# A change to a kernel

A Trainium2 kernel in Tile. Each change is traced through the code before it is run; then its result is given, and at the end why.

## The inputs

From the reference program:

~~~python
D_MODEL = 1024
BATCH = 1
SEQ = 512
DEPTH = 4
N_MIXERS = 4
N_A = (DEPTH + 3) // 4
N_B = (DEPTH + 2) // 4
N_C = (DEPTH + 1) // 4
N_D = DEPTH // 4
HEAD_DIM = 64
NORM_EPS = 1e-5
FFN_HIDDEN = ((8 * D_MODEL + 3 * 256 - 1) // (3 * 256)) * 256
RW_HEADS = D_MODEL // HEAD_DIM
RW_N = HEAD_DIM
RW_DECAY_LORA = 64
RW_AAA_LORA = 64
RW_GATE_LORA = 128
RW_GN_EPS = 64e-5
SW_Q_HEADS = 16
SW_KV_HEADS = 2
SW_GROUP = SW_Q_HEADS // SW_KV_HEADS
SW_WINDOW = 128
SW_BLOCK = 128
ROPE_THETA = 10000.0
SG_CHUNK = 128
SG_WIDTH = 2 * D_MODEL
SG_GROUPS = 16
SG_GROUP_DIM = SG_WIDTH // SG_GROUPS
GLA_HEADS = 4
GLA_DK = D_MODEL // 2
GLA_DV = D_MODEL
GLA_HK = GLA_DK // GLA_HEADS
GLA_HV = GLA_DV // GLA_HEADS
GLA_GATE_LORA = 16
GLA_TAU = 16.0
GLA_CHUNK = 64
kernel_name = 'hybrid_interleaved_rwkv7_swa_sgu_gla'
~~~

The reference program's inputs, by name, type and shape:

~~~text
x: float32 [1, 512, 1024]
positions: int32 [1, 512]
norm_mix: float32 [4, 1024]
norm_ffn: float32 [4, 1024]
ffn_w_in: float32 [4, 1024, 5632]
ffn_w_out: float32 [4, 2816, 1024]
norm_final: float32 [1024]
rw_mu: float32 [1, 6, 1024]
rw_w_rkv: float32 [1, 3, 1024, 1024]
rw_w0: float32 [1, 1024]
rw_w1: float32 [1, 1024, 64]
rw_w2: float32 [1, 64, 1024]
rw_a0: float32 [1, 1024]
rw_a1: float32 [1, 1024, 64]
rw_a2: float32 [1, 64, 1024]
rw_g1: float32 [1, 1024, 128]
rw_g2: float32 [1, 128, 1024]
rw_k_k: float32 [1, 1024]
rw_k_a: float32 [1, 1024]
rw_r_k: float32 [1, 16, 64]
rw_gn_g: float32 [1, 1024]
rw_gn_b: float32 [1, 1024]
rw_w_o: float32 [1, 1024, 1024]
sw_w_qkv: float32 [1, 1024, 1280]
sw_b_qkv: float32 [1, 1280]
sw_sinks: float32 [1, 16]
sw_w_o: float32 [1, 1024, 1024]
sw_b_o: float32 [1, 1024]
sg_w_in: float32 [1, 1024, 4096]
sg_b_in: float32 [1, 4096]
sg_ln_g: float32 [1, 2048]
sg_ln_b: float32 [1, 2048]
sg_w_s: float32 [1, 16, 128, 128]
sg_b_s: float32 [1, 16, 128]
sg_w_o: float32 [1, 2048, 1024]
sg_b_o: float32 [1, 1024]
gla_w_in: float32 [1, 1024, 3088]
gla_w_a2: float32 [1, 16, 512]
gla_b_a: float32 [1, 512]
gla_gn_g: float32 [1, 1024]
gla_w_o: float32 [1, 1024, 1024]
~~~

## The kernel

This version passes the check below. Parts that the changes do not touch are left out, as marked.

~~~python
import bisect
import math
import re
from contextlib import ExitStack
import concourse.bass as bass
import concourse.tile as tile
from concourse import mybir
F32 = mybir.dt.float32
F32R = mybir.dt.float32r
I32 = mybir.dt.int32
AF = mybir.ActivationFunctionType
ALU = mybir.AluOpType
AX = mybir.AxisListType
PSUM = bass.MemoryType.PSUM
P = 128
S = 512
D = 1024
KT = D // P
HID = 2816
HT = HID // P
NB = S // P
# ... lines 22 to 63 left out
        self.buf, self.dims, self.p0, self.lo, self.steps = buf, dims, p0, lo, steps
# ... lines 65 to 80 left out
        dims, p0, lo = [], self.p0, self.lo
# ... lines 82 to 91 left out
    def rearrange(self, pattern, **sizes):
        left, right = [[g.strip("()").split() for g in re.findall(r"\([^)]*\)|\S+", x)] for x in pattern.split("->")]
        at = {}
        for g, (n, s) in zip(left, self.dims):
            known = math.prod(sizes.get(w, 1) for w in g)
            for w in reversed(g):
                m = sizes[w] if w in sizes else n // known
                at[w] = (m, s)
                s *= m
        dims = []
        for g in right:
            n, s = at[g[-1]]
            for w in reversed(g[:-1]):
                assert at[w][0] == 1 or at[w][1] == n * s, pattern
                n *= at[w][0]
            dims.append((n, s))
        return self.derive(dims, lambda t: t.rearrange(pattern, **sizes))
# ... lines 109 to 159 left out
    def tile(self, shape, dtype, name):
        b = Buf(self, shape, dtype, name)
        self.bufs_made.append(b)
        dims, s = [], 1
        for n in reversed(shape[1:]):
            dims.insert(0, (n, s))
            s *= n
        return View(b, [(shape[0], 0)] + dims, 0, 0, ())
class Op:
    __slots__ = ("i", "eng", "call", "deps", "outs", "wait", "cost", "lat", "table", "bufs", "ready", "end", "done", "columns", "form", "turn")
# ... lines 170 to 174 left out
class Program:
# ... lines 176 to 181 left out
        self.tensor, self.vector, self.scalar = Engine(self, "PE", nc.tensor), Engine(self, "DVE", nc.vector), Engine(self, "ACT", nc.scalar)
        self.gpsimd, self.sync = Engine(self, "POOL", nc.gpsimd), Engine(self, "SP", nc.sync)
        self.cold, self.warm, self.fills, self.form = 0.0, None, 0, (P, P, 0, 0)
# ... lines 185 to 187 left out
    def add(self, eng, call, cost, lat):
# ... lines 189 to 201 left out
    def record(self, eng, what, args, kw):
# ... lines 203 to 219 left out
        for v, w in [(v, False) for v in reads] + [(v, True) for v in writes]:
# ... lines 221 to 225 left out
            p0, p1, lo, hi = v.box()
            keep = []
# ... lines 228 to 241 left out
        columns = sum(v.free() == 1 and v is not views[0] and n > 1 for v in views)
# ... lines 243 to 263 left out
    def run(self):
# ... lines 265 to 284 left out
        while order < n:
# ... lines 286 to 293 left out
            for e, lst in avail.items():
                cand, floor = None, None
                for _, i, op in lst:
# ... lines 297 to 314 left out
                    elif s < floor:
# ... lines 316 to 324 left out
            if e == "PE" and self.warm and op.ready > 0.0:
                now["PE"] = self.keep_warm(now["PE"], s, work)
                if now["PE"] > s or self.ahead_of_cold(now, s, op, work):
                    continue
            avail[e].remove((op.turn, i, op))
            if op.table and op.table != table and not (table and op.table in ALSO.get(table, ())):
                table = op.table
            cost = op.cost
# ... lines 333 to 339 stand in the diff
                if work.get(tick - 1, 0.0) < self.BUSY:
                    self.cold += cost
                    cost *= 2
                self.count(work, self.TICK, s, cost, op.columns)
            end = s + cost
            now[e] = end
            fin = end + op.lat
            if op.lat == 2000.0:
# ... lines 348 to 361 left out
            for o in op.outs:
                raw = o.deps[op]
                if o.eng == e and e == "PE" or o.eng == "":
                    t = end
                elif o.eng == e:
                    t = (fin if raw else end) if op.lat != 2000.0 else fin
                else:
                    t = fin if raw else (end + self.SEM if op.lat != 2000.0 else fin)
# ... lines 370 to 376 left out
    def keep_warm(self, now, s, work):
# ... lines 378 to 382 left out
        while True:
            c = 224.0 + (self.TURN if self.form[:2] != (P, P) else 0.0)
# ... lines 385 to 389 left out
            self.form = P, P, 0, 0
# ... lines 391 to 397 left out
    def ahead_of_cold(self, now, s, op, work):
# ... lines 399 to 410 left out
        for _ in range(n):
            cost = 224.0 + (self.TURN if self.form[:2] != (P, P) else 0.0)
            if work.get(int(t // self.TICK) - 1, 0.0) < self.BUSY:
                cost *= 2
            self.form = P, P, 0, 0
# ... lines 416 to 433 left out
        part = min(1.0, ((n + 1) * span - t) / cost)
# ... lines 435 to 444 left out
class K:
    def __init__(self, prog, d, es):
# ... lines 447 to 450 left out
        self.ps = self.pool("ps", 8, space=PSUM)
        nc, c = self.nc, self.const
        self.ident = c.tile([P, P], F32, name="ident")
# ... lines 454 to 456 left out
            t, i = self.ps.tile_pool.tile([P, S], F32, name="ps")[:, :P], self.ident.real()
# ... lines 458 to 472 left out
    def weight_pools(self, raw, part, es=None, **kw):
        self.wr = self.pool("wr", raw, es, **kw)
        self.wh = self.pool("wh", part, es, **kw)
        self.wl = self.pool("wl", part, es, **kw)
# ... lines 477 to 486 left out
    def load_cols(self):
        nc = self.nc
        vec = self.const.tile([P, 2 * P], F32, name="vec")
        for t in range(2):
            raw = self.sm.tile([P, P], F32, name="vraw")
# ... lines 492 to 499 left out
    def slot(self, dt=F32):
        return self.big.tile([P, S], dt, name="slot")
# ... lines 502 to 507 left out
    def bank(self):
        return self.ps.tile([P, S], F32, name="ps")
    def weights(self, view, nk, n, pool=False):
        nc = self.nc
        raw = self.wr.tile([P, 1024], F32, name="wraw")
        hi = self.wh.tile([P, 1024], F32R, name="whi")
        lo = self.wl.tile([P, 1024], F32R, name="wlo")
        m = nk * n
        dst = raw[:, :m]
        nc.sync.dma_start(dst if len(view.shape) == 2 else dst.rearrange("p (k n) -> p k n", k=nk), view)
        nc.scalar.copy(hi[:, :m], raw[:, :m])
        (nc.gpsimd if pool else nc.vector).tensor_sub(lo[:, :m], raw[:, :m], hi[:, :m])
        r = lambda t: t[:, :m].rearrange("p (k n) -> p k n", k=nk)
        return r(hi), r(lo)
    def split(self, src, hi, lo):
        self.nc.scalar.copy(hi, src)
        self.nc.vector.tensor_sub(lo, src, hi)
    def mm3(self, out, ah, al, bh, bl, start, stop):
        mm = self.nc.tensor.matmul
        mm(out, ah, bh, start=start, stop=False, skip_group_check=True)
        mm(out, ah, bl, start=False, stop=False, skip_group_check=True)
        mm(out, al, bh, start=False, stop=stop, skip_group_check=True)
    def gemm(self, w, x, evac, ncol=P):
        ps = self.bank()
        hi, lo = self.weights(w, KT, ncol)
# ... lines 533 to 539 left out
    def gemm_tok(self, w, c0, x, evac, late=False):
        ps = [self.bank() for _ in range(NB)]
        v = w.rearrange("(k p) n -> p k n", p=P)
        ks = self.order(x)
        runs = [ks[i:i + 2] for i in range(0, len(ks), 2)]
# ... lines 545 to 548 left out
        for run in runs:
            parts = [(r, self.weights(v[:, r[0]:r[0] + 2, c0:c0 + S], 2, S)) for r in run]
            for b in range(NB):
                t = slice(b * P, (b + 1) * P)
                for r, (hi, lo) in parts:
                    for j, k in enumerate(r):
                        xh, xl = x[k]
# ... lines 556 to 562 left out
    def finish(self, half, nh):
# ... lines 564 to 566 left out
        for b in bs:
            sq = self.slot()
# ... lines 569 to 575 left out
        for u in range(2):
# ... lines 577 to 584 left out
            for j in range(2):
# ... lines 586 to 593 left out
                xh, xl = self.nx[k]
# ... lines 595 to 597 left out
    def parts(self, ts):
        out = []
        for t in ts:
            n = t.shape[-1]
            hi, lo = self.pair()
# ... lines 603 to 628 left out
    def rcol(self, b0=0, b1=NB):
        nc = self.nc
        ms, col = [self.sm.tile([P, NB], F32, name=n)[:, :b1 - b0] for n in ("ms", "rcol")]
# ... lines 632 to 656 left out
    def rstd(self, ms=None):
        nc = self.nc
        if ms is None:
            col = self.rcol()
        else:
            col = self.sm.tile([P, NB], F32, name="rcol")
            self.rsqrt(col, ms)
        ps = self.bank()
# ... lines 665 to 682 left out
    def add_row(self, ap):
        for nh in range(2):
            row = self.row(ap[:, nh * S:(nh + 1) * S])
# ... lines 686 to 688 left out
    def ffn(self, i, g_next):
        nc, d = self.nc, self.d
        col = self.rcol()
# ... lines 692 to 696 left out
        for n, part in enumerate(PARTS):
# ... lines 698 to 711 left out
        at = {v: k for k, v in self.LEFT.items()}
# ... lines 713 to 720 left out
        for name, ps in self.seven(w, S, x, nsub, apart=last and self.kind == 'final'):
# ... lines 722 to 728 left out
    def seven(self, w, W, x, nsub=4, rows=False, apart=False):
# ... lines 730 to 732 left out
        def load(q):
            t = []
            for k, n in us:
                raw = self.wr.tile([P, 1024], F32, name="wraw")[:, :n * W]
# ... lines 737 to 739 left out
        def add(a, q):
            for (k, n), t in zip(us, a):
                nc.gpsimd.dma_start(t, w[q][:, k * W:(k + n) * W], accum_op=ALU.add)
        def mm(key, ps, raw, first, last):
            xs = x(key)
            for u, (k0, n) in enumerate(us):
                hi = self.wh.tile([P, 1024], F32R, name="whi")[:, :n * W]
                lo = self.wl.tile([P, 1024], F32R, name="wlo")[:, :n * W]
                self.split(raw[u], hi, lo)
                if rows:
                    for j in range(W // P):
                        for k in range(n):
                            xh, xl = xs[(k0 + k) // 2]
# ... lines 753 to 803 left out
    def hidden(self, w, W, x, col, neg, gs, kh):
        nc = self.nc
        got, gate = {}, {}
        def copy(ps):
            e = [self.slot()[:, :W] for _ in range(2)]
            for b in range(2):
                nc.scalar.copy(e[b], ps[b])
            return e
        def give(up, half):
# ... lines 813 to 815 left out
            for j0 in range(0, W // P, 2):
                ps = self.bank()
                n = min(2, W // P - j0)
                for j in range(n):
                    for b in range(2):
                        nc.tensor.transpose(ps[:, (j * 2 + b) * P:(j * 2 + b + 1) * P], up[b][:, (j0 + j) * P:(j0 + j + 1) * P], self.ident)
                t = self.more()[:, :n * 256]
                nc.scalar.copy(t, ps[:, :n * 256])
                gs.setdefault((kh, half), []).append(t)
        for name, ps in self.seven(w, W, x):
            if name in ('m1', 'm5'):
                got[name] = copy(ps)
            elif name == 'm2':
                gate[0] = got['m1']
                for b in range(2):
                    nc.vector.tensor_add(gate[0][b], ps[b], gate[0][b])
                    nc.scalar.activation(gate[0][b], gate[0][b], AF.Silu, scale=col[:, b:b + 1])
            elif name == 'm3':
# ... lines 834 to 836 left out
            elif name == 'm6':
# ... lines 838 to 840 left out
            elif name == 'm7':
                for b in range(2):
                    nc.vector.tensor_add(got['m5'][b], ps[b], got['m5'][b])
            else:
                gate[1] = [self.slot()[:, :W] for _ in range(2)]
                for b in range(2):
                    nc.scalar.activation(gate[1][b], ps[b], AF.Silu, scale=col[:, b + 2:b + 3])
                give(got['m5'], 1)
            yield
    def out_proj(self, w, x, last=True):
        for nh in range(2):
            c = slice(nh * S, nh * S + S)
# ... lines 853 to 857 left out
    def rope_tables(self):
# ... lines 859 to 868 left out
        for nm, off in (("cos", 0.25), ("sin", 0.0)):
            n = self.slot()
            nc.vector.tensor_scalar(n, ang, 0.15915494309189535, off, op0=ALU.mult, op1=ALU.add)
            nc.vector.tensor_scalar(n, n, magic, None, op0=ALU.add)
            nc.vector.tensor_scalar(n, n, magic, off, op0=ALU.subtract, op1=ALU.subtract)
            r = self.slot()
            nc.vector.scalar_tensor_tensor(r, n, -6.28125, ang, op0=ALU.mult, op1=ALU.add)
            nc.vector.scalar_tensor_tensor(r, n, -0.0019350051879882812, r, op0=ALU.mult, op1=ALU.add)
            nc.vector.scalar_tensor_tensor(r, n, -3.0199159819567e-07, r, op0=ALU.mult, op1=ALU.add)
# ... lines 878 to 882 left out
            nc.vector.tensor_scalar(sin[q * 32:(q + 1) * 32, :], sin[q * 32:(q + 1) * 32, :], -1.0, None, op0=ALU.mult)
        return cos, sin
    def rwkv(self, g, g_next, slots):
        nc, d = self.nc, self.d
        ex, inner, early, wide, tall = [ExitStack() for _ in range(5)]
        keepers = self.pool("rk", 16, ex)
        self.rw = self.pool("rw", 1, inner)
        one = lambda name, dt=F32, w=S: self.rw.tile([P, w], dt, name=name)
# ... lines 891 to 897 stand in the diff
        xq, tp = self.pool("xq", 8, tall), self.pool("tp", 3, tall)
        hn = self.h
        ms = self.token_squares()
        v = self.v = self.load_cols()
# ... lines 902 to 918 stand in the diff
            ps = self.bank()
# ... lines 920 to 925 stand in the diff
            nc.sync.dma_start(hn[k], d['x_t'][k * P:(k + 1) * P, :])
            nc.vector.scalar_tensor_tensor(hn[k], hn[k], g(k), rbc if k else near, op0=ALU.mult, op1=ALU.mult)
            b = xq.tile([P, S], F32, name="xx")
            nc.vector.tensor_sub(b[:, 1:], hn[k][:, :S - 1], hn[k][:, 1:])
            nc.vector.tensor_scalar(b[:, 0:1], hn[k][:, 0:1], -1.0, None, op0=ALU.mult)
            xx.append(b)
            hi, lo = self.weights(d['rw_w_k'][k * P:(k + 1) * P, :], 1, D)
            x = mixed(2, k)
            for n in range(KT):
                c = slice(n * P, (n + 1) * P)
                self.mm3(ps[n], hi[:, 0, c], lo[:, 0, c], *x, k == 0, k == KT - 1)
# ... lines 937 to 964 stand in the diff
        tall.close()
        cp = self.pool("cp", 1, early)
        mk = cp.tile([P, 7 * 64 + 1], F32, name="mk")
        nc.sync.dma_start(mk, d['rw_masks'])
        m = lambda j: mk[:, j * 64:(j + 1) * 64]
        self.mk = dict(prod=mk[:, :2 * P], low=(m(4), m(5)), b16=m(6), even=mk[:, 7 * 64:])
        ka1 = cp.tile([P, KT], F32, name="ka1")
        for p in range(KT):
            nc.vector.tensor_scalar(ka1[:, p:p + 1], v['rw_k_a'](p), -1.0, 1.0, op0=ALU.mult, op1=ALU.add)
# ... lines 974 to 978 left out
        self.pl["et"] = self.pl["mt"] = xp
        def ahead(n):
            cs = slice(n * 256, n * 256 + 256)
            wa, g2 = lp.tile([P, 256], F32, name="wa"), lp.tile([P, 256], F32, name="g2")
            nc.sync.dma_start(wa[:64], d['rw_w2'][0][:, cs])
            nc.sync.dma_start(wa[64:], d['rw_a2'][0][:, cs])
            nc.sync.dma_start(g2, d['rw_g2'][0][:, cs])
            half = slice((n % 2) * 256, (n % 2) * 256 + 256)
            sb = dict(n=n, pairs=(2 * n, 2 * n + 1), cs=cs, wa=wa, g2=g2, v=[vt[b][n // 2][:, half] for b in range(NB)])
            subs.append(sb)
            self.rwkv_prepare(sb, rf, kf, twa, keep, sel, rs, ka1)
# ... lines 990 to 994 left out
        def centre(t, m, ps):
            heads = lambda a: a.rearrange("p (h c) -> p h c", h=8)
            nc.scalar.copy(t, ps)
            nc.vector.tensor_reduce(m, heads(t), axis=AX.X, op=ALU.add)
            nc.vector.tensor_scalar(m, m, 1.0 / 64, None, op0=ALU.mult)
            nc.vector.tensor_sub(heads(t), heads(t), m.unsqueeze(2).to_broadcast([P, 8, 64]))
# ... lines 1001 to 1023 left out
    def rwkv_out_proj(self, oo, k0, k1):
        nc = self.nc
        W = 256
        for n in range(D // W):
            c = slice(n * W, (n + 1) * W)
            ps = [self.bank() for _ in range(2)]
            for k in range(k0, k1, 2):
                raw, hi, lo = self.part("et"), self.part("et", F32R), self.part("et", F32R)
                nc.sync.dma_start(raw.rearrange("p (k n) -> p k n", k=2), self.d['rw_w_o'][k * P:(k + 2) * P, c].rearrange("(k p) n -> p k n", p=P))
                nc.scalar.copy(hi, raw)
                nc.vector.tensor_sub(lo, raw, hi)
                for b in range(NB):
                    o, t = ps[b // 2][:, (b % 2) * W:(b % 2 + 1) * W], slice(b * P, (b + 1) * P)
                    for j in range(2):
                        r = slice(j * W, (j + 1) * W)
                        xh, xl = oo[k + j]
                        self.mm3(o, xh[:, t], xl[:, t], hi[:, r], lo[:, r], k + j == k0 and b % 2 == 0, k + j == k1 - 1)
            for b in range(NB):
                nc.vector.tensor_add(self.h[b][:, c], ps[b // 2][:, (b % 2) * W:(b % 2 + 1) * W], self.h[b][:, c])
    def part(self, name, dt=F32, w=S):
        p = self.pl[name]
        return p.tile([P, w], dt, name="slot" if p is self.big else name)
    def rwkv_prepare(self, sb, rf, kf, twa, keep, sel, rs, ka1):
        nc, v = self.nc, self.v
        C, G = 64, 2
        NC = S // C
        DEC = math.exp(-0.5)
        col = lambda j: slice(j * P, (j + 1) * P)
        sb['pend'] = pend = self.sm.tile([P, G, NC], F32, name="pend")
        sb['bonus'] = bonus = self.sm.tile([P, NB, G, 2], F32, name="bonus")
        sb['qk'], sb['kb'], sb['kn'] = [], [], []
        rs3 = rs.rearrange("p (b j) -> p b j", b=NB)
        ew = []
        for i, p in enumerate(sb['pairs']):
            sw, a = self.part("ew"), self.part("ew")
            ew.append((sw, a))
            for t, q, nm in ((sw, slice(0, 64), 'rw_w0'), (a, slice(64, P), 'rw_a0')):
                ps = self.bank()
                nc.tensor.matmul(ps, sb['wa'][q, col(i)], twa[q], start=True, stop=True)
                nc.scalar.activation(t, ps, AF.Sigmoid, bias=v[nm](p))
        for i, p in enumerate(sb['pairs']):
# ... lines 1065 to 1072 left out
            e, ei, kk, wide, kn = [self.part("et") for _ in range(5)]
            nc.vector.tensor_tensor_scan(sw, keep, sw, 0.0, op0=ALU.mult, op1=ALU.add)
            nc.scalar.activation(e, sw, AF.Exp, scale=-DEC)
            nc.scalar.activation(ei, sw, AF.Exp, scale=DEC)
            nc.scalar.copy(wide.rearrange("p (b h d) -> p b h d", b=NB, h=2), rs3[:, :, 2 * p:2 * p + 2].unsqueeze(3).to_broadcast([P, NB, 2, 64]))
            nc.vector.tensor_copy(pend[:, i, :], self.blocks(e, NC)[:, :, C - 1])
            ps = self.bank()
            for b in range(NB):
                nc.tensor.transpose(ps[:, col(b)], wide[:, col(b)], self.ident)
            nc.vector.scalar_tensor_tensor(kk, kf[p], v['rw_k_k'](p), ps, op0=ALU.mult, op1=ALU.mult)
            for c in range(2):
                nc.vector.tensor_mul(mid(qk, c)[:, :, 1:], nat(kk)[:, :, c, 1:], nat(e)[:, :, c, :C - 1])
                nc.vector.tensor_copy(mid(qk, c)[:, :, 0], nat(kk)[:, :, c, 0])
            nc.scalar.activation(kn, a, AF.Identity, scale=v['rw_k_a'](p), bias=ka1[:, p:p + 1])
            nc.vector.tensor_mul(a, a, ei)
            nc.vector.scalar_tensor_tensor(inner(kb), nat(kk), -1.0, nat(a), op0=ALU.mult, op1=ALU.mult)
            nc.vector.tensor_mul(kn, kn, kf[p])
            nc.vector.tensor_mul(outer(kb), nat(kn), nat(ei))
            nc.vector.scalar_tensor_tensor(kn, rf[p], v['rw_r_k'](p), kn, op0=ALU.mult, op1=ALU.mult)
            nc.vector.tensor_mul(outer(qk), nat(rf[p]), nat(e))
# ... lines 1093 to 1105 stand in the diff
        if hf == 0:
            sb['pr'] = self.part("pr" if sb['n'] % 2 else "pa", w=8 * S)
        for i in range(2):
            ps = [self.bank(), self.bank()]
            for c in range(4):
                t = slice((hf * 4 + c) * P, (hf * 4 + c + 1) * P)
                for h in range(2):
                    q = slice(h * 64, (h + 1) * 64)
                    qk = sb['qk'][i].rearrange("p (b x c) -> p b x c", b=NB, x=4)[q, hf * 2 + c // 2, c % 2:c % 2 + 3:2, :]
                    nc.tensor.matmul(ps[h][:, c * P:(c + 1) * P], sb['kb'][i][q, t], qk, start=c == 0, stop=True, skip_group_check=True)
            for h in range(2):
                j = hf * 4 + i * 2 + h
                nc.vector.tensor_mul(two(sb['pr'][:, j * S:(j + 1) * S]), two(ps[h]), mk['prod'].unsqueeze(1).to_broadcast([P, 2, 2 * P]))
    def rwkv_inverse(self, sb):
        nc, mk = self.nc, self.mk
        col = lambda j: slice(j * P, (j + 1) * P)
        zx, n, tt = [self.part("et") for _ in range(3)]
        nc.sync.dma_start(tt[:, :256], self.d['rw_eye'])
        z = sb['pr']
        zc = z.rearrange("p (u t) -> p t u", u=16)
        for k in range(4):
            r, o = slice(k * 32, k * 32 + 32), k % 2 * 32 + (P if k < 2 else 64)
            nc.scalar.copy(zx[r].rearrange("p (t x u) -> p x t u", t=16, x=2), zc[r, o:o + 32, :].rearrange("p (x t) u -> p x t u", x=2))
# ... lines 1129 to 1131 left out
        nc.vector.scalar_tensor_tensor(n3, nb[:, :, 0, :], mk['even'], nb[:, :, 1, :], op0=ALU.mult, op1=ALU.add)
        for i in range(0, 16, 2):
            if i:
                w = n[:, :2 * i * i].rearrange("p (c j m) -> p c j m", c=2, j=i)
                nc.vector.tensor_mul(w, n3[:, i:i + 2, :i].unsqueeze(2).to_broadcast([P, 2, i, i]), t3[:, :i, :i].unsqueeze(1).to_broadcast([P, 2, i, i]))
                nc.vector.tensor_reduce(t3[:, :i, i:i + 2].rearrange("p j c -> p c j"), w, axis=AX.X, op=ALU.add)
            nc.vector.scalar_tensor_tensor(t3[:, :i + 1, i + 1], t3[:, :i + 1, i], n3[:, i + 1, i:i + 1], t3[:, :i + 1, i + 1], op0=ALU.mult, op1=ALU.add)
        nc.scalar.copy(zx.rearrange("p (j b i) -> p j b i", j=16, b=2), t3.unsqueeze(2).to_broadcast([P, 16, 2, 16]))
# ... lines 1140 to 1143 left out
        halves = [(slice(0, 64), j) for j in range(8)], [(slice(64, P), j) for j in range(8)]
        blocks = [x for pair in zip(*halves) for x in pair]
        part = lambda t, r, j: t[r, j * 64:(j + 1) * 64]
        sb['inv'] = []
        for k in range(2):
# ... lines 1149 to 1152 left out
            for lv in range(2):
                ps = self.bank()
                for r, j in blocks:
                    nc.tensor.matmul(part(ps, r, j), part(t0 if lv == 0 else u, r, j), self.ident[r, r], start=True, stop=True)
                if lv == 0:
                    nc.scalar.copy(u, ps)
                else:
                    t0 = self.part("mt")
                    nc.scalar.copy(t0, ps)
# ... lines 1162 to 1173 left out
    def rwkv_direct(self, sb):
        nc = self.nc
        for i in range(2):
            ps = [self.bank() for _ in range(2)]
            kt, tp = self.part("mt"), self.bank()
            for b in range(NB):
                nc.tensor.transpose(tp[:, b * P:(b + 1) * P], sb['qk'][i][:, b * 256 + 64:b * 256 + 192], self.ident)
            nc.scalar.copy(kt, tp)
            for bb in range(2):
                for b in range(2):
                    for h in range(2):
                        for c, ru in ((0, slice(64, P)), (1, slice(0, 64))):
# ... lines 1186 to 1191 left out
    def rwkv_chain(self, sb, tg):
        nc, mk = self.nc, self.mk
        C, G, W = 64, 2, 256
        col = lambda j: slice(j * P, (j + 1) * P)
        hc = lambda i, h: slice(i * P + h * 64, i * P + (h + 1) * 64)
        mm = lambda *a, **k: nc.tensor.matmul(*a, skip_group_check=True, **k)
        lo, hi = slice(0, 64), slice(64, P)
        halves = (lo, hi), (hi, lo)
        heads = [(i, h) for i in range(G) for h in range(2)]
# ... lines 1201 to 1203 left out
        nc.vector.tensor_mul(bm, sb['bonus'].rearrange("p b g h -> p b (g h)"), self.vm[:, :, n * 4:n * 4 + 4])
# ... lines 1205 to 1260 left out
    def rwkv_out(self, sb, ys, tg):
        nc = self.nc
        H, W = 8, 256
        hd = lambda t: t.rearrange("p (h c) -> p h c", h=H)
        bc = lambda t, n=H: t.unsqueeze(2).to_broadcast([P, n, 64])
        N = len(ys) * H
        var, rs = [self.sm.tile([P, 2 * H], F32, name=n)[:, :N] for n in ("gvar", "grs8")]
        for k, (hf, y) in enumerate(ys):
            sq = self.part("out")
# ... lines 1270 to 1273 left out
        for k, (hf, y) in enumerate(ys):
            nc.vector.tensor_mul(hd(y), hd(y), bc(rs[:, k * H:(k + 1) * H]))
            bv = self.part("out")
            for j in range(2):
                b = hf * 2 + j
                for i in range(4):
                    nc.scalar.activation(bv[:, j * W + i * 64:j * W + i * 64 + 64], sb['v'][b][:, i * 64:i * 64 + 64], AF.Identity,
                                         scale=sb['bonus'][:, b, i // 2, i % 2:i % 2 + 1], bias=sb['bm'][:, b, i:i + 1])
# ... lines 1282 to 1295 left out
    def row(self, ap, n=S):
# ... lines 1297 to 1301 left out
    def swa(self, g_next):
# ... lines 1303 to 1308 left out
        after, past = [self.lay.tile([P, P], F32, name=m) for m in ("after", "past")]
# ... lines 1310 to 1313 left out
        _, rbc = self.rstd()
# ... lines 1315 to 1337 left out
        ps = self.bank()
# ... lines 1339 to 1354 left out
    def attend(self, kv, b, q, kd, vt, vd, sink, masks, gs):
        nc = self.nc
        lo = 0 if b else 1
        after, past = [masks[m].unsqueeze(1).to_broadcast([P, n, P]) for m, n in (('after', 2), ('past', 4))]
        t = slice(b * P, (b + 1) * P)
        pr = [self.slot() for _ in range(2)]
# ... lines 1361 to 1364 left out
        for j in range(2):
            ps = [self.bank().rearrange("p (i k c) -> p i k c", i=2, k=2) for _ in range(2)]
            for i in range(2):
                for par in range(2):
                    hs = slice(par * 64, (par + 1) * 64)
# ... lines 1370 to 1404 left out
    def sgu(self, g_next):
        nc, d, v = self.nc, self.d, self.v
        W2 = 2048
        x, raw, made = self.nx, self.xq, {}
# ... lines 1409 to 1414 left out
        at = {v: k for k, v in self.LEFT.items()}
# ... lines 1416 to 1418 left out
        col, rbc = self.rstd()
# ... lines 1420 to 1438 left out
        for c in range(4):
            wr = self.slot()
            nc.sync.dma_start(self.blocks(wr), d['sg_w_s'][0, c * 4:c * 4 + 4].rearrange("g t s -> t g s"))
            ps = self.bank()
            for j in range(4):
                nc.tensor.transpose(ps[:, j * P:(j + 1) * P], wr[:, j * P:(j + 1) * P], self.ident)
# ... lines 1445 to 1449 left out
        rs = self.lay.tile([P, NB], F32, name="lrs")
        nc.vector.tensor_scalar(var, mv[:, :, 1], EPS, None, op0=ALU.add)
        self.rsqrt(rs, var)
        shift = self.lay.tile([P, NB], F32, name="shift")
        nc.vector.scalar_tensor_tensor(shift, mv[:, :, 0], -1.0, rs, op0=ALU.mult, op1=ALU.mult)
        for c in range(4):
            for b in range(NB):
                o = vt[b][c]
                if b >= 2:
                    nc.scalar.activation(o, o, AF.Identity, scale=rs[:, b:b + 1], bias=shift[:, b:b + 1])
                else:
                    nc.vector.tensor_scalar(o, o, mv[:, b, 0:1], rs[:, b:b + 1], op0=ALU.subtract, op1=ALU.mult)
        shared = {}
        def gate(g, ys):
            u, sv = self.slot(), self.slot()
            def ev(ps):
                nc.vector.tensor_mul(u, ps, rbc)
                nc.scalar.activation(u, u, AF.Gelu, bias=v['sg_b_u'](g))
            self.gemm(d['sg_w_u'][g], x, ev)
            if g % 4 == 0:
# ... lines 1470 to 1473 left out
                nc.scalar.copy(rows, ps)
                shared['row'] = bs, rows, tbs
            bs, rows, tbs = shared['row']
            gs = slice((g % 4) * P, (g % 4 + 1) * P)
# ... lines 1478 to 1481 left out
            nc.vector.scalar_tensor_tensor(tb, rows[:, gs], v['sg_ln_b'](g), bs[:, gs], op0=ALU.mult, op1=ALU.add)
            nc.vector.scalar_tensor_tensor(self.blocks(sv), self.blocks(ps), v['sg_ln_g'](g), tb.unsqueeze(1).to_broadcast([P, NB, P]),
                                           op0=ALU.mult, op1=ALU.add)
            kh, j = g % 8 // 4, g % 4
            for half in range(2):
                t = slice(half * 256, half * 256 + 256)
# ... lines 1488 to 1508 left out
    def chunk_keep(self, C):
        keep = self.slot()
        self.nc.vector.memset(keep, 1.0)
        self.nc.vector.memset(self.blocks(keep, S // C)[:, :, 0:1], 0.0)
        return keep
    def gla(self, g_next):
        nc, d, v = self.nc, self.d, self.v
        H, DV, C = 4, 256, 64
        NC = S // C
# ... lines 1518 to 1525 stand in the diff
        whole[1][1] = x('x22')
        whole[1][0] = self.parts(raw[0, 1])
        col, rbc = self.rstd()
        rbq, rbk = self.slot(), self.slot()
        nc.vector.tensor_scalar(rbq, rbc, 128.0 ** -0.5, None, op0=ALU.mult)
        nc.vector.tensor_scalar(rbk, rbc, -1.0, None, op0=ALU.mult)
        neg = self.sm.tile([P, NB], F32, name="ncol")
# ... lines 1533 to 1560 stand in the diff
                    nc.scalar.activation(t[:, c], ps[:, c], AF.Abs, bias=v['gla_b_a'](hd))
                nc.scalar.activation(t, t, AF.Exp, scale=-1.0)
                nc.scalar.activation(t, t, AF.Ln, bias=1.0)
                nc.vector.tensor_sub(z, z, t)
                nc.vector.tensor_tensor_scan(t, keep, z, 0.0, op0=ALU.mult, op1=ALU.add)
                nc.scalar.activation(eb, t, AF.Exp, scale=1.0 / 16)
                nc.scalar.activation(ei, t, AF.Exp, scale=-1.0 / 16)
                nc.vector.tensor_copy(dc[:, u, :], self.blocks(eb, NC)[:, :, C - 1])
                d2 = twos(dc[:, u, :])
# ... lines 1570 to 1580 left out
            def att(half):
                u = pr * 2 + half
                chunk = lambda t, c: t.rearrange("p (j c t) -> p j c t", j=NB, c=2)[:, :, c, :]
                near = (q0, q1)[half]
                nc.scalar.copy(chunk(q[u], 0), chunk(near, 0))
                nc.vector.tensor_mul(chunk(q[u], 1), chunk(near, 1), two[half][2].unsqueeze(2).to_broadcast([P, NB, C]))
                ps = self.bank()
                for b in range(NB):
                    t_ = slice(b * P, (b + 1) * P)
# ... lines 1590 to 1595 left out
                for b in range(NB):
                    nc.tensor.transpose(ps[:, b * P:(b + 1) * P], ks[:, b * P:(b + 1) * P], self.ident)
                nc.scalar.copy(kt[u], ps)
            for name, ps in self.seven(d['gla_w_qk'][pr], 256, x, rows=True):
                if name == 'm1':
                    nc.scalar.copy(q0, ps)
                elif name == 'm2':
                    nc.vector.tensor_add(q0, ps, q0)
                    nc.vector.tensor_mul(q0, q0, two[0][0])
                elif name == 'm5':
                    nc.scalar.copy(kh[1], ps)
                elif name == 'm3':
                    nc.vector.tensor_add(kh[0], ps, kh[1])
                elif name == 'm4':
# ... lines 1610 to 1619 left out
        todo = [s for pr in range(2) for s in [scores(pr)] * 7]
        for _ in range(LEAD):
            next(todo.pop(0))
        for name, ps in self.seven(d['gla_w_vg'][0], S, x):
            for b in range(2):
                new = {'m1': [(b, 0)], 'm5': [(b, 1), (b + 2, 1)], 'm4': [(b + 2, 0)]}.get(name, [])
                for t, c in new:
                    vt[t][c] = self.slot()
                    nc.scalar.activation(vt[t][c], ps[b], AF.Identity, scale=scale(t, c))
                if not new:
                    t, c = {'m2': (b, 0), 'm3': (b, 1), 'm6': (b, 1), 'm7': (b + 2, 1)}[name]
                    nc.vector.scalar_tensor_tensor(vt[t][c], ps[b], scale(t, c), vt[t][c], op0=ALU.mult, op1=ALU.add)
            for _ in range(min(RATE, len(todo))):
                next(todo.pop(0))
# ... lines 1634 to 1660 left out
        part = lambda ts, hd, b: ts[hd // 2 * 2 + b // 2][:, (hd % 2 * 2 + b % 2) * P:][:, :P]
        def attend(b):
            po = [self.bank(), self.bank()]
            ss, rs = self.sm.tile([P, H], F32, name="ss"), self.sm.tile([P, H], F32, name="grs")
            new = [self.slot(), self.slot()] if b < NB - 1 else None
            for hd in range(H):
# ... lines 1667 to 1681 left out
                sq = self.slot()
# ... lines 1683 to 1714 left out
    def to_features(self, y, oo, b):
        ps = self.bank()
        for j in range(4):
            self.nc.tensor.transpose(ps[:, j * P:(j + 1) * P], y[:, j * P:(j + 1) * P], self.ident)
        for j in range(4):
            self.split(ps[:, j * P:(j + 1) * P], oo[j][0][:, b * P:(b + 1) * P], oo[j][1][:, b * P:(b + 1) * P])
    def store(self):
        nc = self.nc
        for bs in ((0, 1), (2,), (3,)):
            col = self.rcol(bs[0], bs[-1] + 1)
            for j, b in enumerate(bs):
                l, r = self.h[b][:, :S], self.h[b][:, S:]
                nc.vector.scalar_tensor_tensor(l, l, col[:, j:j + 1], self.g[0], op0=ALU.mult, op1=ALU.mult)
                nc.scalar.activation(r, r, AF.Identity, scale=col[:, j:j + 1])
                nc.sync.dma_start(self.d['out'][b * P:(b + 1) * P, :], self.h[b])
def consts():
    import numpy as np
    i = np.arange(P)
    freq = (10000.0 ** (-2.0 * (i % 32) / 64)).astype(np.float32).reshape(P, 1)
    s, t = i[:, None], i[None, :]
    s6, t6 = s % 64, t % 64
    even, odd = np.where(t < 64, s6 <= t6, s6 < t6), np.where(t < 64, s6 < t6, s6 <= t6)
# ... lines 1737 to 1739 left out
    masks = np.concatenate([m.astype(np.float32) for m in masks], axis=1)
    f = np.arange(256)
    eye = np.broadcast_to((f // 16 == f % 16).astype(np.float32), (P, 256)).copy()
    return {'rw_masks': masks, 'rw_eye': eye, 'rope_freq': freq}
def vec_rows():
    n = dict(norm_mix=32, rw_mu=48, norm_ffn=32, sw_b_qkv=10, sg_b_u=16, gla_b_a=4, sg_ln_g=16, sg_ln_b=16)
# ... lines 1746 to 1753 left out
def arrays(inputs):
    import numpy as np
    a = {n: np.ascontiguousarray(inputs[n]) for n in _INS}
    a.update(consts())
    def groups(w, n=P):
        k, m = w.shape
        return np.ascontiguousarray(w.reshape(k // P, P, m // n, n).transpose(2, 1, 0, 3)).reshape(m // n, P, k // P * n)
    a['x_t'] = np.ascontiguousarray(a['x'][0].T)
    a['x'] = a['x'][0]
    a['norm_final'] = a['norm_final'].reshape(1, D)
    vecs = np.zeros((2 * P, P), np.float32)
    for n, (r, m) in vec_rows().items():
        src = inputs['sg_b_in'][:, :2048] if n == 'sg_b_u' else inputs[n]
        vecs[r:r + m] = np.asarray(src).reshape(m, P)
    a['vecs'] = vecs
    def quarters(w, rows, cols, W):
        n = rows[1] - rows[0]
        t = [w[r:r + n, c:c + W].reshape(n // P, P, W).transpose(1, 0, 2).reshape(P, -1) for c in cols for r in rows]
        return np.stack(t)
    w_in, w_out = a.pop('ffn_w_in'), a.pop('ffn_w_out')
    starts = [sum(WIDTHS[:j]) for j in range(7)]
    block = lambda w, j: quarters(w, (0, D // 2), (starts[j], HID + starts[j]), WIDTHS[j])
    a['ffn_w_a'] = np.stack([np.stack([block(w, j) for j in range(4)]) for w in w_in])
    a['ffn_w_b'] = np.stack([np.stack([block(w, j) for j in (4, 5)]) for w in w_in])
    part = lambda w, p: quarters(w, (starts[p[0]], starts[p[1]]), (0, S), S)
    a['ffn_o_a'] = np.stack([np.stack([part(w, p) for p in PARTS[1:]]) for w in w_out])
    a['ffn_o_b'] = np.stack([part(w, PARTS[0]) for w in w_out])
    rkv = a.pop('rw_w_rkv')[0]
# ... lines 1782 to 1787 stand in the diff
    a['sw_w_o'] = quarters(a['sw_w_o'], (0, D // 2), (0, S), S)
    w = a.pop('sg_w_in')[0]
    top = (0, D // 2)
    a['sg_w_u'] = groups(w[:, :2048])
    a['sg_w_v'] = np.stack([quarters(w, top, (c, c + S), S) for c in (2048, 3072)])
    a['sg_w_o'] = np.stack([quarters(a['sg_w_o'][r:r + D], top, (0, S), S) for r in (0, D)])
    w = a.pop('gla_w_in')[0]
    half = (0, D // 2)
    a['gla_w_qk'] = np.stack([quarters(w, half, (p * 256, 512 + p * 256), 256) for p in range(2)])
    a['gla_w_vg'] = np.stack([quarters(w, half, (c, c + S), S) for c in (1024, 2048)])
    a['gla_w_o'] = quarters(a['gla_w_o'], half, (0, S), S)
    a['gla_w_al'] = groups(w[:, 3072:], 16)[0]
# ... lines 1800 to 1811 left out
def trace(prog, d, es, stages):
    k = K(prog, d, es)
    k.h = k.eight()
    g_mix = lambda i: (lambda j: k.v['norm_mix'](i * KT + j))
    g_ffn = lambda i: (lambda j: k.v['norm_ffn'](i * KT + j))
    for n, st in enumerate(stages):
# ... lines 1818 to 1822 left out
        if nxt is None:
            g = [k.row(d['norm_final'][:, c * S:(c + 1) * S]) for c in range(2)]
# ... lines 1825 to 1828 left out
        elif st[1] == 0:
# ... lines 1830 to 1833 left out
_INS = ['x', 'positions', 'norm_mix', 'norm_ffn', 'ffn_w_in', 'ffn_w_out', 'norm_final',
        'rw_mu', 'rw_w_rkv', 'rw_w0', 'rw_w1', 'rw_w2', 'rw_a0', 'rw_a1', 'rw_a2', 'rw_g1', 'rw_g2',
        'rw_k_k', 'rw_k_a', 'rw_r_k', 'rw_gn_g', 'rw_gn_b', 'rw_w_o',
        'sw_w_qkv', 'sw_b_qkv', 'sw_sinks', 'sw_w_o', 'sw_b_o',
        'sg_w_in', 'sg_b_in', 'sg_ln_g', 'sg_ln_b', 'sg_w_s', 'sg_b_s', 'sg_w_o', 'sg_b_o',
        'gla_w_in', 'gla_w_a2', 'gla_b_a', 'gla_gn_g', 'gla_w_o']
STAGES = [('mix', 0), ('ffn', 0), ('mix', 1), ('ffn', 1), ('mix', 2), ('ffn', 2), ('mix', 3), ('ffn', 3)]
def kernel(**inputs):
    import numpy as np
# ... lines 1843 to 1851 left out
    return r.results[0]["out"].reshape(1, S, D)
~~~

## The check

Each version is built for the chip and then run in the instruction-level simulator with its race detector on. The run must end, and the outputs must be finite and agree with the reference within bounds. A version can fail by a data race, a semaphore race, a deadlock, NaN or inf, wrong values, a read of memory that it has not written, or a refusal by the build. The simulator fills memory that was never written with NaN and refuses most reads of bytes that still belong to an earlier tile. Tile gives a tile its slot at its first write; tiles of one tag take their slots in the order in which the code first writes them, while other ready work may be reordered; a deadlock over slots is found when the kernel is built.

## Change 1, to the kernel above

~~~diff
--- before.py
+++ after.py
@@ -333,7 +333,7 @@
             if e == "PE":
                 if op.form[:2] != self.form[:2]:
                     cost += self.TURN
-                elif op.form[0] == 64 and op.form[2] != self.form[2] or op.form[1] == 64 and op.form[3] != self.form[3]:
+                elif op.form[0] <= 64 and op.form[2] != self.form[2] or op.form[1] <= 64 and op.form[3] != self.form[3]:
                     cost *= 0.5
                 self.form = op.form
                 tick = int(s // self.TICK)
@@ -891,7 +891,7 @@
         vt = [[one(f"v{b}{c}") for c in range(2)] for b in range(NB)]
         twa, tg = one("twa"), one("tg")
         lp = self.pool("lp", 2, inner)
-        keep, sel, rs = one("keep"), one("sel", w=30), one("kkrs", w=NB * 16)
+        keep, sel, rs = one("keep"), one("sel", w=70), one("kkrs", w=NB * 16)
         vm = self.vm = one("vm", w=NB * 16).rearrange("p (b h) -> p b h", b=NB)
         self.weight_pools(3, 2, wide, side="right")
         self.big = xp = self.pool("xp", 24, wide, side="right")
@@ -902,17 +902,17 @@
         nc.vector.memset(keep, 1.0)
         nc.vector.memset(self.blocks(keep, S // 64)[:, :, 0:1], 0.0)
         nc.vector.memset(sel, 0.0)
-        nc.vector.memset(sel[:64, 14:15], 1.0)
-        nc.vector.memset(sel[64:, 15:16], 1.0)
-        selr = one("selr", F32R, 30)
-        nc.vector.tensor_copy(selr, sel)
+        nc.vector.memset(sel[:64, 6:7], 1.0)
+        nc.vector.memset(sel[64:, 7:8], 1.0)
         near, rbc = self.rstd(ms)
         xx = []
+        def blend(c, k):
+            t = tp.tile([P, S], F32, name="t")
+            nc.vector.scalar_tensor_tensor(t, xx[k], v['rw_mu'](c * KT + k), hn[k], op0=ALU.mult, op1=ALU.add)
+            return t
         def mixed(c, k):
-            t = tp.tile([P, S], F32, name="t")
             x = xp.tile([P, S], F32R, name="slot"), xp.tile([P, S], F32R, name="slot")
-            nc.vector.scalar_tensor_tensor(t, xx[k], v['rw_mu'](c * KT + k), hn[k], op0=ALU.mult, op1=ALU.add)
-            self.split(t, *x)
+            self.split(blend(c, k), *x)
             return x
         def lora(c, w, m, out, f):
             hi, lo = self.weights(w, KT, m)
@@ -920,6 +920,16 @@
             for k in range(KT):
                 self.mm3(ps[:m], hi[:, k, :], lo[:, k, :], *mixed(c, k), k == 0, k == KT - 1)
             nc.scalar.activation(out, ps[:m], f)
+        def twin():
+            w = self.wr.tile([P, 1024], F32, name="wraw")
+            nc.sync.dma_start(w, d['rw_wa1'])
+            ps = self.bank()
+            for k in range(KT):
+                for c in range(2):
+                    q = slice(c * 64, c * 64 + 64)
+                    nc.tensor.matmul(ps[q], w[:, k * P:][:, q], blend(1 + 3 * c, k), start=k == 0, stop=k == KT - 1, skip_group_check=True)
+            nc.scalar.activation(twa[:64], ps[:64], AF.Tanh)
+            nc.scalar.activation(twa[64:], ps[64:], AF.Identity)
         rf, kf = [[keepers.tile([P, S], F32, name="rk") for _ in range(KT)] for _ in range(2)]
         ps = [self.bank() for _ in range(KT)]
         for k in range(KT):
@@ -937,28 +947,26 @@
         for n in range(KT):
             nc.scalar.copy(kf[n], ps[n])
         heads = self.bank()
-        for n in range(KT):
-            sq, part = tp.tile([P, S], F32, name="t"), (xp.tile([P, S], F32R, name="slot"), xp.tile([P, S], F32R, name="slot"))
-            nc.scalar.activation(sq, kf[n], AF.Square, scale=v['rw_k_k'](n))
-            self.split(sq, *part)
-            for j in range(2):
-                nc.tensor.matmul(heads[:16], selr[:, 14 - 2 * n:30 - 2 * n], part[j], start=n + j == 0, stop=n + j == KT)
+        for n in range(KT // 2):
+            for c in range(2):
+                sq = tp.tile([P, S], F32, name="t")
+                nc.scalar.activation(sq, kf[n + 4 * c], AF.Square, scale=v['rw_k_k'](n + 4 * c))
+                nc.tensor.matmul(heads[c * 64:c * 64 + 8], sel[:, 6 - 2 * n:14 - 2 * n], sq, start=n == 0, stop=n == KT // 2 - 1, skip_group_check=True)
         x = [mixed(0, k) for k in range(KT)]
         for n in range(KT):
             self.gemm(d['rw_w_r'][n], x, lambda ps: nc.scalar.copy(rf[n], ps))
             if n == 1:
-                hs = tp.tile([P, S], F32, name="t")
-                nc.scalar.copy(hs[:16], heads[:16])
                 ps = self.bank()
-                for b in range(NB):
-                    nc.tensor.transpose(ps[:, b * 16:(b + 1) * 16], hs[:16, b * P:(b + 1) * P], self.ident[:16, :16])
+                for c in range(2):
+                    hs = tp.tile([P, S], F32, name="t")
+                    nc.scalar.copy(hs[:8], heads[c * 64:c * 64 + 8])
+                    for b in range(NB):
+                        nc.tensor.transpose(ps[:, b * 16 + c * 8:b * 16 + c * 8 + 8], hs[:8, b * P:(b + 1) * P], self.ident[:8, :8])
                 hc = self.sm.tile([P, NB * 16], F32, name="kkss")
                 nc.vector.tensor_scalar(hc, ps[:, :NB * 16], 1e-24, None, op0=ALU.max)
                 self.rsqrt(rs, hc)
-            if n == 0:
-                lora(1, d['rw_w1'], 64, twa[:64], AF.Tanh)
-            if n == 2:
-                lora(4, d['rw_a1'], 64, twa[64:], AF.Identity)
+            if n == 1:
+                twin()
             if n == 4:
                 lora(5, d['rw_g1'], P, tg, AF.Sigmoid)
         x = [mixed(3, k) for k in range(KT)]
@@ -1093,13 +1101,13 @@
             sb['kn'].append(kn)
         ps = self.bank()
         for i in range(G):
-            nc.tensor.matmul(ps[:4], sel[:, 14 - 2 * i:18 - 2 * i], sb['kn'][i], start=i == 0, stop=i == G - 1)
+            nc.tensor.matmul(ps[i * 64:i * 64 + 64], sel[:, 6:], sb['kn'][i], start=True, stop=True)
         row = self.part("et")
-        nc.scalar.copy(row[:4], ps[:4])
+        nc.scalar.copy(row, ps)
         ps = self.bank()
         for b in range(NB):
-            nc.tensor.transpose(ps[:, b * 4:b * 4 + 4], row[:4, col(b)], self.ident[:4, :4])
-        nc.vector.tensor_copy(bonus.rearrange("p b g h -> p (b g h)"), ps[:, :16])
+            nc.tensor.transpose(ps[:, col(b)], row[:, col(b)], self.ident)
+        nc.vector.tensor_copy(bonus, ps.rearrange("p (b g h) -> p b g h", b=NB, g=G)[:, :, :, :2])
     def rwkv_products(self, sb, hf):
         nc, mk = self.nc, self.mk
         two = lambda t: t.rearrange("p (b c) -> p b c", b=2)
@@ -1518,8 +1526,11 @@
         x = self.operand()
         mask = self.chunk_mask(P, False, "glm")
         keep = self.chunk_keep(C)
-        wa = self.slot()[:16, :]
-        nc.sync.dma_start(wa, d['gla_w_a2'][0])
+        wa = self.slot()
+        for c in range(2):
+            nc.sync.dma_start(wa[c * 64:c * 64 + 16], d['gla_w_a2'][0])
+        wl = self.slot()
+        nc.sync.dma_start(wl[:, :KT * 16], d['gla_w_al'])
         gn = [self.row(d['gla_gn_g'][:, c * S:(c + 1) * S]) for c in range(2)]
         raw = self.xq
         whole = [[x('x11') if not nh else x('x12') for nh in range(2)], [None, None]]
@@ -1533,28 +1544,30 @@
         nc.vector.tensor_scalar(neg, col, -1.0, None, op0=ALU.mult)
         scale = lambda t, c: (neg if c else col)[:, t:t + 1]
         self.begin(g_next)
-        al = self.slot()[:16, :]
-        hi, lo = self.weights(d['gla_w_al'], KT, 16)
+        al = self.slot()
         ps = self.bank()
+        for k in range(KT):
+            for half in range(2):
+                x2 = raw[k // 4, half][k % 4 // 2][:, k % 2 * 256:][:, :256]
+                nc.tensor.matmul(ps[half * 64:half * 64 + 16, :256], wl[:, k * 16:k * 16 + 16], x2, start=k == 0, stop=k == KT - 1, skip_group_check=True)
         for half in range(2):
-            for k in range(KT):
-                xh, xl = whole[half][k // 4][k % 4 // 2]
-                t = slice(k % 2 * 256, k % 2 * 256 + 256)
-                self.mm3(ps[:16, half * 256:half * 256 + 256], hi[:, k, :], lo[:, k, :], xh[:, t], xl[:, t], half + k == 0, k == KT - 1)
-        nc.vector.tensor_mul(al, ps[:16], rbc[:16])
+            r = slice(half * 64, half * 64 + 16)
+            nc.vector.tensor_mul(al[r, :256], ps[r, :256], rbc[r, half * 256:half * 256 + 256])
         q, at, kt = [], [], []
         dc = self.lay.tile([P, H, NC], F32, name="dc")
         twos = lambda t: t.rearrange("p (j c) -> p j c", c=2)
         def scores(pr):
             two, kh = [], []
+            decay = [self.bank(), self.bank()]
+            for i in range(2):
+                hd, c = pr * 2 + i, slice(i * 256, i * 256 + 256)
+                for half in range(2):
+                    r = slice(half * 64, half * 64 + 16)
+                    nc.tensor.matmul(decay[half][:, c], wa[r, hd * P:(hd + 1) * P], al[r, :256], start=i == 0, stop=True, skip_group_check=True)
             for half in range(2):
                 u = pr * 2 + half
                 t, z, eb, ei = [self.slot() for _ in range(4)]
-                ps = self.bank()
-                for i in range(2):
-                    hd, c = pr * 2 + i, slice(i * 256, i * 256 + 256)
-                    nc.tensor.matmul(ps[:, c], wa[:, hd * P:(hd + 1) * P], al[:, half * 256:half * 256 + 256], start=i == 0, stop=True,
-                                     skip_group_check=True)
+                ps = decay[half]
                 for i in range(2):
                     hd, c = pr * 2 + i, slice(i * 256, i * 256 + 256)
                     nc.vector.tensor_scalar(z[:, c], ps[:, c], v['gla_b_a'](hd), 0.0, op0=ALU.add, op1=ALU.min)
@@ -1782,6 +1795,7 @@
     a['rw_w_r'], a['rw_w_k'], a['rw_w_v'] = groups(rkv[0]), np.ascontiguousarray(rkv[1]), np.ascontiguousarray(rkv[2])
     for n, m in (('rw_w1', 64), ('rw_a1', 64), ('rw_g1', P)):
         a[n] = groups(a[n][0], m)[0]
+    a['rw_wa1'] = np.concatenate([a.pop(n).reshape(P, KT, 64) for n in ('rw_w1', 'rw_a1')], axis=2).reshape(P, KT * P)
     a['sw_w_qkv'] = groups(a['sw_w_qkv'][0])
     for n in ('rw_w_o', 'sw_w_o', 'sg_w_o', 'gla_w_o'):
         a[n] = a[n][0]
~~~

### Trace

1. Hunks in order.
- 333: the PE cost rule changes `== 64` to `<= 64`; scheduling only.
- 891: `sel` grows from 30 to 70 columns in pool `rw`.
- 902: the ones move to columns 6 and 7; `selr` is removed; `blend` is split out of `mixed` (pool `tp`, 3 slots, tag "t").
- 920: new `twin`: one `wraw` tile, one bank, fp32 matmuls into `ps[0:64]` and `ps[64:128]`.
- 937: `heads` becomes two groups, at partitions 0:8 and 64:72; `hs` is two copies; 8x8 identity transposes; `twin()` runs at n == 1.
- 1093: the bonus matmul has M=64 at partitions 0 and 64; full transposes; strided copy to `bonus`.
- 1518: `wa` is loaded twice, at partitions 0:16 and 64:80; new slot `wl`.
- 1533: `al` from fp32 matmuls on `raw`, halves at partitions 0 and 64; two `decay` banks.
- 1782: host array `rw_wa1`; `rw_w1` and `rw_a1` are popped.

2. Cost rule. It changes an estimate and so the emission order. Dependencies come from `v.box()` in `record`, not from `cost`, so values are unaffected.

3. `rw_wa1` layout. Each `groups(..., 64)[0]` is [128, 8*64], indexed p, k, n. After the concatenate, column k*128 + c*64 + n holds w1 for c=0 and a1 for c=1. `w[:, k * P:][:, q]` at k=0, c=1 is columns 64:128; at k=7, c=1 it is 960:1024, inside 1024. `blend(1 + 3 * c, k)` gives mix 1 and mix 4, the numbers of the removed `lora(1, ...)` and `lora(4, ...)`. Does anything still look up the popped names? The two removed `lora` calls were the printed users. The lines that build `d` are left out.

4. `twin` accumulation: do two open groups in one bank clear each other? At k=0, c=0 `start` covers partitions 0:64; at k=0, c=1 `start` covers 64:128. The Trainium skill, PSUM — Partial Sum Buffer, states that a first matmul clears bits over the bank only on the quadrants it writes, and that groups in different quadrants are independent. Quadrants 0,1 against 2,3 are disjoint. Both take K=128 from partition 0, so they are column tiles, which may share a bank. Operands are both F32, N=512, one bank. The activations keep their partition ranges and write all of `twa`.

5. `tp` slots: `blend` writes "t" on DVE and one matmul reads it; sixteen tiles rotate through 3 slots. At n == 1 the two `hs` tiles come first and are freed by four transposes each, which need only `ps` and `ident`. No tile is held across a later allocation. `wraw`: `twin` holds one of 3 slots through 16 matmuls that need no further `wraw`, so later `weights` calls wait and proceed. Banks live at n == 1: `heads`, the transpose bank, the `twin` bank and gemm banks, fewer than 8.

6. `heads` indices. `sel[:, 6 - 2 * n:14 - 2 * n]`: n=0 is 6:14, ones at local 0,1; n=1 is 4:12, local 2,3; n=3 is 0:8, local 6,7. Group c row 2n+h is head 2(n+4c)+h = 8c+2n+h. The transposes write column b*16 + c*8 + row, so the 16 heads per block are in the order `rs3[:, :, 2 * p:2 * p + 2]` reads. All 64 columns are written before `hc` reads `ps[:, :NB * 16]`. Groups sit in quadrant 0 and quadrant 2, each with its own start at n=0 and stop at n=3. The start at M=8 writes all 8 rows, zeros included, since `memset(sel, 0.0)` covers 70 columns.

7. `nc.scalar.copy(hs[:8], heads[64:72])`: input starts at partition 64, output at 0. Is that legal? The Trainium skill, SBUF — State Buffer, states that each operand has its own start address and the instruction one channel count. Both starts are multiples of 32 and the count is 8 on both sides. The read covers rows that step 6 shows written. A builder check on unequal starts is not printed; this stays a small open risk. The transposes are single writes to disjoint columns; clearing bits leaves earlier data in place.

8. Bonus. `sel[:, 6:]` is 64 columns, ones at local 0 and 1. i=0 writes partitions 0:64, i=1 writes 64:128, each with start and stop, so `nc.scalar.copy(row, ps)` reads a fully written bank. Rows 0,1 and 64,65 hold head sums, the rest zeros. After transposing, column b*128 + g*64 + h is block b, pair g, head h. `rearrange("p (b g h) -> p b g h", b=4, g=2)` gives h = 512/8 = 64, and `[:, :, :, :2]` is [128,4,2,2], the shape of `bonus`.

9. GLA `al`. `wl[:, :128]` is written by DMA; `wl[:, k*16:k*16+16]` ends at 128 for k=7. Is `raw[k // 4, half]` the tile behind the old `whole[half][k // 4]`? `whole[1][0] = self.parts(raw[0, 1])` gives whole[half=1][kh=0] = raw[0,1], so `raw` is keyed (kh, half), as the new code indexes. The inner index `k % 4 // 2` and columns `k % 2 * 256` match the removed lines. Whether keys (0,0), (1,0), (1,1) are present and still intact here is decided in lines left out; `self.begin` is also left out. Groups start at k=0 on partitions 0:16 and 64:80, different quadrants, columns 0:256.

10. `tensor_mul(al[r, :256], ps[r, :256], rbc[r, half*256:...])`: one PSUM input, all three at the same start partition. `rbc` was used as a full [128,512] tile (`rbq`, `rbk`), so rows 64:80 are written. Tokens of half 1 pair with columns 256:512, as before.

11. `decay`. `wa[r]` and `al[r]` start at the same partition, 0 or 64, both written ranges. These are different row tiles; could they collide in a bank? `decay[half]` gives each row tile its own bank. Within a bank, i=0 starts, clearing bits on all quadrants; i=1 writes columns 256:512 with bits clear and overwrites. `decay[1]` is held until its half is evacuated. `scores` runs interleaved with `seven`, so banks could run short: the extra is one bank, and its readers need only `big` slots and `v`. The bank count of `seven` and the size of `big` (one more slot, `wl`, freed after 16 matmuls) are left out.

12. Precision and removed blocks. Three-term F32R products give way to plain F32 matmuls on unsplit values, no coarser. The removed code carried no waits of its own; ordering is derived from accesses. SBUF change: `sel` adds 160 bytes, `selr` frees 120.

13. Weighing. No printed line yields a certain fault. Possible ones, in order met: a refusal of the partition-shifted copy, a slot cycle from `decay` or `wl`, and the state of `raw`. The riskiest new access is the paired accumulation in one bank, closed by `q = slice(c * 64, c * 64 + 64)` and by `decay = [self.bank(), self.bank()]`. The version is expected to pass.

Verdict before the run: it passes the check (chance of passing: 77 in 100).

### Result

The version passed the check.

## Why change 1 passed

A near version failed with a data race:

~~~text
PsumBankConflict: PSUM bank conflict (core 0): PE WRITE(ps_751) and the earlier PE WRITE(ps_751) both use PSUM bank 6, partitions 0-31, and nothing orders them: the earlier instruction is PE instruction #320 and engine PE is only synchronized with PE instructions through #291. PSUM collision: two Tensor Engine matmuls from different row tiles (stationary operands at SBUF partitions 0 and 64, tiling mode 32x128) write the same PSUM bank quadrant (partitions 0-127 and 0-127) without ordering. The PE array runs different row tiles of one tiling mode concurrently; on trn2 this is NRT error 1004 (PSUM_COLLISION) at 4 or more fp32 columns per matmul and silently wrong sums at 1-2 columns.
[cut]
~~~

From that version to this one:

~~~diff
--- before.py
+++ after.py
@@ -957,11 +957,10 @@
             self.gemm(d['rw_w_r'][n], x, lambda ps: nc.scalar.copy(rf[n], ps))
             if n == 1:
-                hs = tp.tile([P, S], F32, name="t")
                 ps = self.bank()
                 for c in range(2):
-                    q = slice(c * 64, c * 64 + 8)
-                    nc.scalar.copy(hs[q], heads[q])
+                    hs = tp.tile([P, S], F32, name="t")
+                    nc.scalar.copy(hs[:8], heads[c * 64:c * 64 + 8])
                     for b in range(NB):
-                        nc.tensor.transpose(ps[:, b * 16 + c * 8:b * 16 + c * 8 + 8], hs[q, b * P:(b + 1) * P], self.ident[q, q])
+                        nc.tensor.transpose(ps[:, b * 16 + c * 8:b * 16 + c * 8 + 8], hs[:8, b * P:(b + 1) * P], self.ident[:8, :8])
                 hc = self.sm.tile([P, NB * 16], F32, name="kkss")
                 nc.vector.tensor_scalar(hc, ps[:, :NB * 16], 1e-24, None, op0=ALU.max)
~~~

The weak point is a set of PE writes into one PSUM bank whose operands start at different SBUF partitions. The Trainium skill, PSUM — Partial Sum Buffer, and the message agree on the rule: different row tiles of one tiling mode must not write one bank quadrant unordered. The skill page adds that column tiles may share a bank on disjoint partitions.

The near version copied with `nc.scalar.copy(hs[q], heads[q])` and transposed `hs[q, b * P:(b + 1) * P]` against `self.ident[q, q]`. So c=0 read SBUF partitions 0:8 and c=1 read 64:72, and all 8 transposes wrote partitions 0-127 of the single `ps`. This matches the message: "stationary operands at SBUF partitions 0 and 64, tiling mode 32x128", outputs "0-127 and 0-127". The printed part of the message names no source line; the bank is identified by this match and by the diff, since these are the only lines that differ. Disjoint columns of 8 do not help, and the message puts 4 or more columns at error 1004.

The passing version moves both groups to partition 0 with `nc.scalar.copy(hs[:8], heads[c * 64:c * 64 + 8])` and uses `self.ident[:8, :8]`, so all 8 transposes share one row tile.

The other new row-tile pair, `wa[r, ...]` with `al[r, :256]`, gets one bank per half from `decay = [self.bank(), self.bank()]`. The partition-shifted copy on a chip: not run.

The trace in hindsight. The forecast held. One statement is too wide: step 12 speaks of three-term F32R products, which holds for the two `lora` calls and `al`, but the removed `heads` sum had two terms, `selr` against `part[0]` and `part[1]`. Steps 4 and 11 applied the row-tile and column-tile rule correctly to `twin` and `decay`. Step 7 reached the deciding line but treated the shifted copy only as a refusal risk; it closed the 8 transposes on disjoint columns and never asked which row tile they use, which is what the near version broke. Step 13 named another access as riskiest. The result settles, for the check only: no refusal of the shifted copy, no slot cycle from `decay` or `wl`, `raw` intact, no lookup of the popped names. Steps 3, 9, 10 and 11 rested on left-out lines.

To carry over. When a change splits work over partitions 0 and 64, list for every PSUM bank the SBUF start partition of each matmul's and each transpose's operands. Different starts in one tiling mode writing the same quadrant need separate banks, a copy to a common start, or a wait or an explicit drain between them; disjoint columns are not enough.
